# Start-up loads reordered and split, and part of the weights' low-half subtraction moved from GpSimd to the Vector engine

A Trainium2 kernel in raw Bass, reviewed for correctness before it was run.

## The reference

~~~python
import math
import jax, jax.numpy as jnp
from jax import lax
import numpy as np
D_MODEL = 1024
BATCH = 1
SEQ = 512
DEPTH = 1
DEC_BATCH = 1
DEC_SEQ = 256
PAST_LEN = 128
HEAD_DIM = 64
N_HEADS_A = 8
N_HEADS_B = 8
N_KV_B = 2
WIDTH_A = N_HEADS_A * HEAD_DIM
WIDTH_B = N_HEADS_B * HEAD_DIM
KV_WIDTH_B = N_KV_B * HEAD_DIM
MIX_WIDTH = WIDTH_A + WIDTH_B
DILATED_PATTERNS = ((128, 1), (512, 4), (2048, 16))
GRID_W = 64
ROPE_THETA = 10000.0
Q_BLOCK = 128
LN_EPS = 1e-5
RMS_EPS = 1e-6
NEG_BIG = -1e30
DEEPNORM_ALPHA = (2.0 * DEPTH) ** 0.25
DEEPNORM_BETA = (8.0 * DEPTH) ** -0.25
IN_SIZES = (WIDTH_A, WIDTH_A, WIDTH_A, WIDTH_A, WIDTH_B, KV_WIDTH_B, KV_WIDTH_B, WIDTH_B)
IN_WIDTH = 4 * WIDTH_A + 2 * WIDTH_B + 2 * KV_WIDTH_B
IN_SPLITS = tuple(int(v) for v in np.cumsum(IN_SIZES)[:-1])
kernel_name = "hymba_dilated_gqa_axial_encoder"
def _rope_cos_sin(pos, dim):
    inv_freq = 1.0 / (ROPE_THETA ** (jnp.arange(0, dim, 2, dtype=jnp.float32) / dim))
    ang = pos.astype(jnp.float32)[:, None] * inv_freq[None, :]
    ang = jnp.concatenate([ang, ang], axis=-1)
    return jnp.cos(ang), jnp.sin(ang)
def _rope(x, cos, sin):
    xf = x.astype(jnp.float32)
    x1, x2 = jnp.split(xf, 2, axis=-1)
    rot = jnp.concatenate([-x2, x1], axis=-1)
    return (xf * cos[None, :, None, :] + rot * sin[None, :, None, :]).astype(x.dtype)
def _axial_rope(x, row, col):
    half = x.shape[-1] // 2
    cr, sr = _rope_cos_sin(row, half)
    cc, sc = _rope_cos_sin(col, half)
    return jnp.concatenate([_rope(x[..., :half], cr, sr), _rope(x[..., half:], cc, sc)], axis=-1)
def _rms_norm_heads(x, g):
    xf = x.astype(jnp.float32)
    xf = xf * lax.rsqrt(jnp.mean(xf * xf, axis=-1, keepdims=True) + RMS_EPS)
    return (xf * g.astype(jnp.float32)).astype(x.dtype)
def _dilated_attention(q, k, v):
    b, n, h, dh = q.shape
    scale = dh ** -0.5
    nb = n // Q_BLOCK
    qb = q.reshape(b, nb, Q_BLOCK, h, dh).transpose(1, 0, 2, 3, 4)
    starts = jnp.arange(nb, dtype=jnp.int32) * Q_BLOCK
    def block(args):
        q_blk, start = args
        qpos = start + jnp.arange(Q_BLOCK, dtype=jnp.int32)
        lses, outs = [], []
        for window, dil in DILATED_PATTERNS:
            half = window // (2 * dil)
            offs = dil * jnp.arange(-half, half + 1, dtype=jnp.int32)
            kpos = qpos[:, None] + offs[None, :]
            valid = (kpos >= 0) & (kpos < n)
            kidx = jnp.clip(kpos, 0, n - 1)
            kg = k[:, kidx]
            vg = v[:, kidx]
            s = jnp.einsum('bqhd,bqlhd->bhql', q_blk, kg,
                           preferred_element_type=jnp.float32) * scale
            s = jnp.where(valid[None, None], s, NEG_BIG)
            m = jnp.max(s, axis=-1, keepdims=True)
            p = jnp.exp(s - m)
            den = jnp.sum(p, axis=-1, keepdims=True)
            o = jnp.einsum('bhql,bqlhd->bqhd', p, vg.astype(jnp.float32))
            o = o / jnp.transpose(den, (0, 2, 1, 3))
            lse = jnp.transpose((m + jnp.log(den))[..., 0], (0, 2, 1))
            lses.append(lse)
            outs.append(o)
        w = jax.nn.softmax(jnp.stack(lses, axis=0), axis=0)
        out = jnp.sum(w[..., None] * jnp.stack(outs, axis=0), axis=0)
        return out.astype(q.dtype)
    out = lax.map(block, (qb, starts))
    return out.transpose(1, 0, 2, 3, 4).reshape(b, n, h, dh)
def _gqa_attention(q, k, v):
    b, n, hq, dh = q.shape
    hkv = k.shape[2]
    g = hq // hkv
    scale = dh ** -0.5
    nb = n // Q_BLOCK
    qb = q.reshape(b, nb, Q_BLOCK, hkv, g, dh).transpose(1, 0, 2, 3, 4, 5)
    def block(q_blk):
        s = jnp.einsum('bqkgd,bskd->bkgqs', q_blk, k,
                       preferred_element_type=jnp.float32) * scale
        p = jax.nn.softmax(s, axis=-1)
        o = jnp.einsum('bkgqs,bskd->bqkgd', p, v.astype(jnp.float32))
        return o.astype(q.dtype)
    out = lax.map(block, qb)
    return out.transpose(1, 0, 2, 3, 4, 5).reshape(b, n, hq, dh)
def _layer_norm(x, g, b):
    xf = x.astype(jnp.float32)
    mu = jnp.mean(xf, axis=-1, keepdims=True)
    var = jnp.mean(jnp.square(xf - mu), axis=-1, keepdims=True)
    y = (xf - mu) * lax.rsqrt(var + LN_EPS) * g.astype(jnp.float32) + b.astype(jnp.float32)
    return y.astype(x.dtype)
def _layer(x, w_in, w_out, q_norm, k_norm, ln_g, ln_b):
    b, n, _ = x.shape
    rows = n // GRID_W
    pos = jnp.arange(n, dtype=jnp.int32)
    row = jnp.repeat(jnp.arange(rows, dtype=jnp.int32), GRID_W)
    col = jnp.tile(jnp.arange(GRID_W, dtype=jnp.int32), rows)
    h = jnp.einsum('bnd,de->bne', x, w_in)
    qa, ka, va, ga, qb, kb, vb, gb = jnp.split(h, IN_SPLITS, axis=-1)
    cos, sin = _rope_cos_sin(pos, HEAD_DIM)
    qa = _rope(qa.reshape(b, n, N_HEADS_A, HEAD_DIM), cos, sin)
    ka = _rope(ka.reshape(b, n, N_HEADS_A, HEAD_DIM), cos, sin)
    va = va.reshape(b, n, N_HEADS_A, HEAD_DIM)
    out_a = _dilated_attention(qa, ka, va).reshape(b, n, WIDTH_A) * jax.nn.silu(ga)
    qb = _axial_rope(_rms_norm_heads(qb.reshape(b, n, N_HEADS_B, HEAD_DIM), q_norm), row, col)
    kb = _axial_rope(_rms_norm_heads(kb.reshape(b, n, N_KV_B, HEAD_DIM), k_norm), row, col)
    vb = vb.reshape(b, n, N_KV_B, HEAD_DIM)
    out_b = _gqa_attention(qb, kb, vb).reshape(b, n, WIDTH_B) * jax.nn.silu(gb)
    f = jnp.einsum('bne,ed->bnd', jnp.concatenate([out_a, out_b], axis=-1), w_out)
    return _layer_norm(DEEPNORM_ALPHA * x + f, ln_g, ln_b)
def setup_inputs(seed: int = 0) -> dict:
    key = jax.random.key(seed)
    ks = jax.random.split(key, 8)
    x_prompt = jax.random.normal(ks[0], (BATCH, SEQ, D_MODEL), jnp.float32)
    x_sample = jax.random.normal(ks[1], (DEC_BATCH, DEC_SEQ, D_MODEL), jnp.float32)
    col_scale = np.concatenate([
        np.ones(WIDTH_A), np.ones(WIDTH_A), np.full(WIDTH_A, DEEPNORM_BETA), np.ones(WIDTH_A),
        np.ones(WIDTH_B), np.ones(KV_WIDTH_B), np.full(KV_WIDTH_B, DEEPNORM_BETA), np.ones(WIDTH_B),
    ]).astype(np.float32)
    w_in = jax.random.normal(ks[2], (DEPTH, D_MODEL, IN_WIDTH), jnp.float32) * (D_MODEL ** -0.5)
    w_in = w_in * jnp.asarray(col_scale)[None, None, :]
    w_out = jax.random.normal(ks[3], (DEPTH, MIX_WIDTH, D_MODEL), jnp.float32) * (MIX_WIDTH ** -0.5) * DEEPNORM_BETA
    q_norm = 1.0 + 0.02 * jax.random.normal(ks[4], (DEPTH, HEAD_DIM), jnp.float32)
    k_norm = 1.0 + 0.02 * jax.random.normal(ks[5], (DEPTH, HEAD_DIM), jnp.float32)
    ln_g = 1.0 + 0.02 * jax.random.normal(ks[6], (DEPTH, D_MODEL), jnp.float32)
    ln_b = 0.02 * jax.random.normal(ks[7], (DEPTH, D_MODEL), jnp.float32)
    return {"x_prompt": x_prompt, "x_sample": x_sample, "w_in": w_in, "w_out": w_out,
            "q_norm": q_norm, "k_norm": k_norm, "ln_g": ln_g, "ln_b": ln_b}
def reference(x_prompt, x_sample, w_in, w_out, q_norm, k_norm, ln_g, ln_b):
    y_prompt = x_prompt
    y_sample = x_sample
    for i in range(DEPTH):
        y_prompt = _layer(y_prompt, w_in[i], w_out[i], q_norm[i], k_norm[i], ln_g[i], ln_b[i])
        y_sample = _layer(y_sample, w_in[i], w_out[i], q_norm[i], k_norm[i], ln_g[i], ln_b[i])
    return (y_prompt, y_sample)
_drawn_inputs = setup_inputs
def setup_inputs(seed=0):
    import zlib
    import numpy as np
    out = dict(_drawn_inputs(seed))
    spreads = {}
    factors = {'q_norm': 27.684, 'k_norm': 22.899, 'ln_g': 7.48, 'ln_b': 7.843}
    for name, (base, spread) in spreads.items():
        noise = np.random.default_rng([zlib.crc32(name.encode()), seed]).standard_normal(out[name].shape)
        drawn = base * np.exp(spread * noise) if base else spread * noise
        out[name] = __import__('jax').numpy.asarray(drawn.astype(out[name].dtype))
    for name, factor in factors.items():
        out[name] = (out[name] * factor).astype(out[name].dtype)
    return out
~~~

## The kernel before

This version passed the check below.

Parts that the change does not touch are left out, as marked.

~~~python
import math
from contextlib import ExitStack
import numpy as np
import concourse.bass as bass
from concourse import mybir
F32 = mybir.dt.float32
F32R = mybir.dt.float32r
ALU = mybir.AluOpType
ACT = mybir.ActivationFunctionType
AX = mybir.AxisListType
P = 128
D_MODEL = 1024
SEQ, DEC_SEQ = 512, 256
HEAD_DIM = 64
N_HEADS_A, N_HEADS_B, N_KV_B = 8, 8, 2
WIDTH_A, WIDTH_B, KV_WIDTH = N_HEADS_A * HEAD_DIM, N_HEADS_B * HEAD_DIM, N_KV_B * HEAD_DIM
DILATED_PATTERNS = ((128, 1), (512, 4), (2048, 16))
GRID_W = 64
ROPE_THETA = 10000.0
LN_EPS, RMS_EPS = 1e-5, 1e-6
ALPHA = 2.0 ** 0.25
SCALE = HEAD_DIM ** -0.5
NEG_BIG = -1e30
QT = SEQ // P
ST = DEC_SEQ // P
TILES = QT + ST
TOK = TILES * P
KT = D_MODEL // P
CW = 256
HPC = CW // HEAD_DIM
IN_WIDTH = 4 * WIDTH_A + 2 * WIDTH_B + 2 * KV_WIDTH
IN_CHUNKS, OUT_CHUNKS = IN_WIDTH // CW, D_MODEL // CW
COL = dict(qa=0, ka=WIDTH_A, va=2 * WIDTH_A, qb=3 * WIDTH_A, kb=3 * WIDTH_A + WIDTH_B,
           vb=3 * WIDTH_A + WIDTH_B + KV_WIDTH)
H_WIDTH = COL["vb"] + KV_WIDTH
CHUNKS = IN_CHUNKS + OUT_CHUNKS
ORDER = [10, 8, 11, 9, 12, 0, 2, 4, 6, 1, 3, 5, 7]
KEYS_B = 10
ALONE = 3
NORM, ROPE, VALUE, GATE = range(4)
KIND = {8: NORM, 9: NORM, 10: NORM, 11: GATE, 12: GATE, 0: ROPE, 1: ROPE, 2: ROPE, 3: ROPE,
        4: VALUE, 5: VALUE, 6: GATE, 7: GATE}
HOME = {10: COL["kb"], 8: COL["qb"], 9: COL["qb"] + CW, 11: 4, 12: 6, 0: 0, 1: CW, 2: 2 * CW, 3: 3 * CW,
        4: 4 * CW, 5: 5 * CW, 6: 0, 7: 2}
SLICES = KT // 2
RAW = 2
RING = 6
HEADS = N_HEADS_B + N_HEADS_A
UNITS = QT + 1
NU = HEADS * UNITS
GROUPS = QT // 2 + 1
PRING = 4
LAG = 3
STEPS = NU + LAG + 1
SPLIT_STEPS = (73, 75, 77, 79, 80, 81, 82)
OUT_IN_DRAIN = 4
BESIDE = ((0, 3), (5, 9), (55, 44), (62, 50), (65, 52), (72, 54))
MASK_W = (QT - 1) * P + SEQ
C_IDENT, C_MASK = 0, P
C_COSA = C_MASK + MASK_W
C_SINA = C_COSA + QT * HEAD_DIM
C_COSB = C_SINA + QT * HEAD_DIM
C_SINB = C_COSB + QT * HEAD_DIM
C_W = C_SINB + QT * HEAD_DIM
def shape_constants():
    c = np.zeros((P, C_W), np.float32)
    c[:, C_IDENT:C_IDENT + P] = np.eye(P, dtype=np.float32)
    dist = np.arange(P)[:, None] - np.arange(MASK_W)[None, :] + (QT - 1) * P
    count = sum(((dist % dil == 0) & (abs(dist) <= dil * (window // (2 * dil)))).astype(np.int64)
                for window, dil in DILATED_PATTERNS)
    c[:, C_MASK:C_MASK + MASK_W] = np.where(count > 0, np.log(np.maximum(count, 1)) / SCALE, NEG_BIG)
# ... lines 72 to 93 left out
def build(nc, x_prompt, x_sample, w_in, w_out, q_norm, k_norm, ln_g, ln_b, consts, y_prompt, y_sample):
    ctx = ExitStack()
    with ctx:
        def sb(name, shape, dt=F32):
            return ctx.enter_context(nc.sbuf_tensor(name, shape, dt))
        def sem(name):
            return ctx.enter_context(nc.semaphore(name))
        t_hi = sb("t_hi", [P, KT, TOK], F32R)
        t_lo = sb("t_lo", [P, KT, TOK], F32R)
        w_hi = sb("w_hi", [P, RING, 2, CW], F32R)
        w_lo = sb("w_lo", [P, RING, 2, CW], F32R)
        q_st = sb("q_st", [P, 2, TOK], F32R)
        k_hi = sb("k_hi", [P, 2, TOK], F32R)
# ... lines 107 to 112 left out
        mix_t = sb("mix_t", [P, KT, TOK])
        raw = sb("raw", [P, RAW, 2, CW])
        cst = sb("cst", [P, C_W])
        cos_k = sb("cos_k", [P, QT, HEAD_DIM])
        sin_k = sb("sin_k", [P, QT, HEAD_DIM])
# ... lines 118 to 130 left out
        scr = sb("scr", [P, TILES * HPC])
        ident = cst[:, C_IDENT:C_IDENT + P]
        cos_b = cst[:, C_COSB:C_COSB + QT * HEAD_DIM].rearrange("p (t d) -> p t d", d=HEAD_DIM)
        sin_b = cst[:, C_SINB:C_SINB + QT * HEAD_DIM].rearrange("p (t d) -> p t d", d=HEAD_DIM)
        stats = cst[:, C_COSB:C_COSB + TILES * OUT_CHUNKS * 6] \
            .rearrange("p (t c s) -> p t c s", c=OUT_CHUNKS, s=6)
        mv = cst[:, C_SINB:C_SINB + TILES * 2].rearrange("p (t s) -> p t s", s=2)
        lnr = cst[:, C_SINB + TILES * 2:C_SINB + TILES * 6].rearrange("p (t s) -> p t s", s=4)
        def table(at, t):
            k = t if t < QT else t - QT
            return cst[:, at + k * HEAD_DIM:at + (k + 1) * HEAD_DIM]
        bank = [ctx.enter_context(nc.psum_tensor(f"bank{i}", [P, 512], F32)) for i in range(8)]
        acc, s_ps, pt_ps, o_ps, t_ps = bank[0:2], bank[2:4], bank[4:6], bank[6], bank[7]
        x_loaded = [sem(f"x_loaded{t}") for t in range(TILES)]
        consts_loaded = sem("consts_loaded")
        norms_loaded = sem("norms_loaded")
        raw_loaded = [sem(f"raw_loaded{i}") for i in range(RAW)]
        hi_done = sem("w_hi_done")
        lo_done = sem("w_lo_done")
        tables_ready = sem("tables_ready")
        pool_consts = sem("pool_consts")
        xt_written, xt_hi, xt_lo = sem("xt_written"), sem("xt_hi"), sem("xt_lo")
        acc_ready = sem("acc_ready")
        act_evacuated, dve_evacuated = sem("act_evacuated"), sem("dve_evacuated")
        tanh_done = sem("tanh_done")
        products_ready, rope_added = sem("products_ready"), sem("rope_added")
        squared, summed, rstd_ready, normed = sem("squared"), sem("summed"), sem("rstd_ready"), sem("normed")
        pool_step, dve_step = sem("pool_step"), sem("dve_step")
        t_written, t_hi_done, t_lo_done = sem("t_written"), sem("t_hi_done"), sem("t_lo_done")
        v_split, keys_doubled = sem("v_split"), sem("keys_doubled")
        s_ready, s_masked = sem("s_ready"), sem("s_masked")
        exp_done = sem("exp_done")
        pt_ready, pt_hi_done, pt_lo_done = sem("pt_ready"), sem("pt_hi_done"), sem("pt_lo_done")
        pv_done, low_copied = sem("pv_done"), sem("low_copied")
        den_inverted, scaled, mixed = sem("den_inverted"), sem("scaled"), sem("mixed")
        mix_hi, mix_lo_pool, mix_lo_dve = sem("mix_hi"), sem("mix_lo_pool"), sem("mix_lo_dve")
        slice_used = sem("slice_used")
        xres_loaded = sem("xres_loaded")
        ln_loaded = sem("ln_loaded")
        stats_ready, ln_rstd, ln_normed, ln_scaled, y_ready = (
            sem("stats_ready"), sem("ln_rstd"), sem("ln_normed"), sem("ln_scaled"), sem("y_ready"))
        stored = sem("stored")
        block = ctx.enter_context(nc.Block())
        AHEAD = (IN_CHUNKS + 1) * SLICES + RAW
        def kind_of(c):
            return KIND[ORDER[c]] if c < IN_CHUNKS else None
        parts = [2 * (CW // P) if kind_of(c) == GATE else TILES for c in range(CHUNKS)]
        items = [(c, n) for c in range(CHUNKS) for n in range(parts[c])]
        index = {item: i for i, item in enumerate(items)}
        IN_ITEMS = index[(IN_CHUNKS, 0)]
# ... lines 181 to 205 left out
        WIDE = 4
# ... lines 207 to 210 left out
        def chunk_end(list_, w_chunk):
            c = ORDER.index(w_chunk)
            return sum(1 for item in list_ if item[0] <= c)
        def copies_through(w_chunk):
            c = ORDER.index(w_chunk)
            return evac[index[(c, parts[c] - 1)]][1]
        def heads_chunk(j, what):
            if j < N_HEADS_B:
                return {"q": 8 + j // HPC, "k": KEYS_B, "v": KEYS_B}[what]
            return {"q": 0, "k": 2, "v": 4}[what] + (j - N_HEADS_B) // HPC
        def late_tiles(c, n):
            return range(n * TILES // parts[c], (n + 1) * TILES // parts[c])
        def slices_at(c, n):
            at = {1: [0], 3: [1], 5: [2, 3]} if parts[c] == TILES else {0: [0], 2: [1], 3: [2, 3]}
            return [(c + 1) * SLICES + s for s in at.get(n, [])]
        def chunk_source(c):
            if c < IN_CHUNKS:
                w, at, order = w_in, ORDER[c] * CW, list(range(KT))
            else:
                w, at, order = w_out, (c - IN_CHUNKS) * CW, split_order
            return w[:, at:at + CW].rearrange("(k p) n -> p k n", p=P), order
        def x_rows(t):
            return x_prompt[t * P:(t + 1) * P, :] if t < QT else x_sample[(t - QT) * P:(t - QT + 1) * P, :]
        def y_rows(t):
            return y_prompt[t * P:(t + 1) * P, :] if t < QT else y_sample[(t - QT) * P:(t - QT + 1) * P, :]
        own_kv = [j == 0 or head_columns(j)[4] != head_columns(j - 1)[4] for j in range(HEADS)]
        def staging(j):
            return [("q", j)] + ([("k", j)] if own_kv[j] else []) + [("r", j)]
# ... lines 239 to 252 left out
        def groups_at(u):
            v = u - LAG - 1
            return [group_of(v)] if 0 <= v < NU and (v == NU - 1 or group_of(v + 1) != group_of(v)) else []
        def mixed_through(j):
            return GROUPS * (j + 1)
        def transposed_at(u):
            return group_of(u) % 2, u % UNITS % 2
        def norm_heads(c):
            return N_KV_B if ORDER[c] == KEYS_B else HPC
        @block.sync
        def _(sp):
            def load_slice(g):
                if g >= RAW:
                    sp.wait_ge(lo_done, g - RAW + 1)
                c, s = divmod(g, SLICES)
                source, order = chunk_source(c)
                k = order[2 * s]
                sp.dma_start(raw[:, g % RAW, :, :], source[:, k:k + 2, :]) \
                    .then_inc(raw_loaded[g % RAW], 16)
            for t in range(TILES):
                sp.dma_start(h[:, t, 0:D_MODEL], x_rows(t)).then_inc(x_loaded[t], 16)
                if t < RAW:
                    load_slice(t)
            for g in range(RAW, AHEAD):
                load_slice(g)
            sp.wait_ge(t_written, staged[HEADS - 1])
            sp.wait_ge(v_split, HEADS // 2 + N_KV_B)
            for t in range(TILES):
                sp.dma_start(h[:, t, 0:D_MODEL], x_rows(t)).then_inc(xres_loaded, 16)
            for n, src in enumerate((ln_g, ln_b)):
                for k in range(2):
                    sp.dma_start(h[:, 2 * n + k, 2 * WIDTH_A:3 * WIDTH_A],
                                 src[None, k * 512:(k + 1) * 512].to_broadcast([P, 512])).then_inc(ln_loaded, 16)
            for g in range(AHEAD, CHUNKS * SLICES):
                load_slice(g)
            for t in range(TILES):
                for n in range(2):
                    sp.wait_ge(y_ready, 2 * t + n + 1)
                    cols = slice(n * 512, (n + 1) * 512)
                    sp.dma_start(y_rows(t)[:, cols], h[:, t, cols]).then_inc(stored, 16)
            sp.wait_ge(stored, 2 * 16 * TILES)
        @block.tensor
        def _(pe):
            def transpose_batch(dst, pieces):
                for n, src in enumerate(pieces):
                    ins = nc.tensor.transpose(dst[0:src.shape[-1], n * P:(n + 1) * P], src, ident)
                return ins
            def x_transposes(t):
                pe.wait_ge(x_loaded[t], 16)
                for b in range(2):
                    i = 2 * t + b
                    if i >= 2:
                        pe.wait_ge(xt_lo, i - 1)
                    transpose_batch(pt_ps[i % 2], [h[:, t, (4 * b + n) * P:(4 * b + n + 1) * P] for n in range(4)]) \
                        .then_inc(xt_written, 1)
            def accumulate(c, n, m):
                i = index[(c, n)]
                k = chunk_source(c)[1][m]
                g = c * SLICES + m // 2
                out = accumulator(i)
                if m == 0 and last_in_bank(i) >= 0 and out in acc:
                    pe.wait_ge(*evac[last_in_bank(i)])
                if n == 0 and m % 2 == 0:
                    pe.wait_ge(lo_done, g + 1)
                if c == IN_CHUNKS and n == 0:
                    if k >= N_HEADS_A // 2:
                        pe.wait_ge(mix_lo_pool, m + 1)
                    else:
                        pe.wait_ge(mix_lo_dve, m + 1 - N_HEADS_B // 2)
                w_h, w_l = w_hi[:, g % RING, m % 2, :], w_lo[:, g % RING, m % 2, :]
                if kind_of(c) == GATE:
                    e, cols = n // 2, slice(0, SEQ) if n % 2 == 0 else slice(SEQ, TOK)
                    a_hi, a_lo = w_h[:, e * P:(e + 1) * P], w_l[:, e * P:(e + 1) * P]
                    b_hi, b_lo = t_hi[:, k, cols], t_lo[:, k, cols]
                    out = out[:, 0:cols.stop - cols.start]
                else:
# ... lines 329 to 334 left out
                if m == KT - 1:
                    ins.then_inc(acc_ready, 1)
                elif n == parts[c] - 1 and m % 2 == 1:
                    ins.then_inc(slice_used, 1)
            def project(c, n):
                for m in range(KT):
                    accumulate(c, n, m)
            def wide_tile(m):
                if m == 0:
                    pe.wait_ge(s_masked, NU)
                for n in range(WIDE):
                    accumulate(IN_CHUNKS, n, m)
            def t_batch(b):
                n = t_count[b]
                if n:
                    pe.wait_ge(t_lo_done, n)
                qc, kc, _, _, kv, _ = head_columns(b[1])
                if b[0] == "q":
                    pe.wait_ge(rope_added, chunk_end(ropes, heads_chunk(b[1], "q")))
                    pieces = [h[:, t, qc:qc + HEAD_DIM] for t in range(QT)]
                elif b[0] == "k":
                    pe.wait_ge(keys_doubled, kv + 1)
                    pieces = [k_two[:, t, :] for t in range(QT)]
                else:
# ... lines 359 to 362 left out
            def scores(u):
                j, k = divmod(u, UNITS)
                kv = head_columns(j)[4]
                if k == 0:
                    pe.wait_ge(t_lo_done, staged[j])
                if u >= 2:
                    pe.wait_ge(s_masked, u - 1)
                out = s_ps[u % 2]
                q = q_st[:, j % 2, :]
# ... lines 372 to 382 left out
            def prob_transposes(u):
                pe.wait_ge(scaled, u + 1)
                if u >= 2:
                    pe.wait_ge(pt_lo_done, u - 1)
                transpose_batch(pt_ps[u % 2], [prob[:, u % PRING, n * P:(n + 1) * P] for n in range(4)]) \
                    .then_inc(pt_ready, 1)
            def values(g):
                j, k = divmod(g, GROUPS)
                kv = head_columns(j)[4]
                if k == 0:
                    pe.wait_ge(v_split, kv + 1)
                if g:
                    pe.wait_ge(mixed, g)
                u = UNITS * j + 2 * k
                sample = k == GROUPS - 1
                pe.wait_ge(pt_lo_done, u + (1 if sample else 2))
                base, keys = (QT, ST) if sample else (0, QT)
                o = o_ps[:, 0:2 * P].rearrange("p (t q) -> p t q", t=2)
                for n in range(keys):
                    if sample:
                        hi, lo = (a[:, g % 2, 0, :].rearrange("p (t n q) -> p t n q", n=ST, q=P)[:, :, n, :]
                                  for a in (p_hi, p_lo))
                    else:
                        hi, lo = (a[:, g % 2, :, n * P:(n + 1) * P] for a in (p_hi, p_lo))
                    v = v_st[:, kv % 2, base + n, :]
                    passes = [(o, v, hi), (o[0:HEAD_DIM], v[:, 0:HEAD_DIM], lo)]
                    last = n == keys - 1
                    for out, lhs, rhs in passes[::-1] if last else passes:
                        ins = nc.tensor.matmul(out, lhs, rhs, start=(n == 0 and rhs is hi), stop=(last and rhs is hi))
                ins.then_inc(pv_done, 1)
            pe.wait_ge(consts_loaded, 16)
            x_transposes(0)
            for t in range(TILES):
                if t + 1 < TILES:
                    x_transposes(t + 1)
                pe.wait_ge(xt_lo, 2 * t + 2)
                project(0, t)
            for c in range(1, ALONE):
                for n in range(parts[c]):
                    project(c, n)
            for b, item in zip(first, first_items):
                t_batch(b)
                project(*item)
# ... lines 426 to 438 left out
            for m in range(OUT_IN_DRAIN, KT):
                wide_tile(m)
            for c in range(IN_CHUNKS, CHUNKS):
                for n in range(WIDE if c == IN_CHUNKS else 0, parts[c]):
                    project(c, n)
        def t_destination(b):
            j = b[1]
            kv = head_columns(j)[4]
            if b[0] == "q":
                return [(0, SEQ, q_st[0:HEAD_DIM, j % 2, 0:SEQ])]
            if b[0] == "k":
                return [(0, SEQ, k_hi[:, kv % 2, 0:SEQ])]
            out = [(0, DEC_SEQ, q_st[0:HEAD_DIM, j % 2, SEQ:TOK])]
            if own_kv[j]:
                out.append((DEC_SEQ, 2 * DEC_SEQ, k_hi[:, kv % 2, SEQ:TOK]))
            return out
        @block.scalar
        def _(act):
            act.dma_start(cst[:], consts[:, :]).then_inc(consts_loaded, 16)
            act.dma_start(norms[:, 0, :], q_norm[None, :].to_broadcast([P, HEAD_DIM])).then_inc(norms_loaded, 16)
            act.dma_start(norms[:, 1, :], k_norm[None, :].to_broadcast([P, HEAD_DIM])).then_inc(norms_loaded, 16)
            def weights_high(g):
                act.wait_ge(raw_loaded[g % RAW], 16 * (g // RAW + 1))
                if g >= RING:
                    c, s = divmod(g - RING, SLICES)
                    if s < SLICES - 1:
                        act.wait_ge(slice_used, (SLICES - 1) * c + s + 1)
                    else:
                        act.wait_ge(acc_ready, index[(c, parts[c] - 1)] + 1)
                nc.scalar.activation(w_hi[:, g % RING, :, :], raw[:, g % RAW, :, :], ACT.Copy).then_inc(hi_done, 1)
            def x_high(t):
                for b in range(2):
                    i = 2 * t + b
                    act.wait_ge(xt_written, i + 1)
                    nc.scalar.activation(t_hi[:, 4 * b:4 * b + 4, t * P:(t + 1) * P],
                                         pt_ps[i % 2][:].rearrange("p (n q) -> p n q", n=4), ACT.Copy) \
                        .then_inc(xt_hi, 1)
            def evacuate(c, n):
                i = index[(c, n)]
                kind = kind_of(c)
                if kind == ROPE:
                    return
                act.wait_ge(acc_ready, i + 1)
                if kind == GATE:
                    m = gates.index((c, n))
                    w = SEQ if n % 2 == 0 else DEC_SEQ
                    if m >= 1:
                        act.wait_ge(dve_evacuated, m)
                    if n == 0:
                        act.wait_ge(summed, TILES * sum(1 for d in norm_chunks if d < c))
                    nc.scalar.activation(tanh[:, 0:w], acc[i % 2][:, 0:w], ACT.Tanh, scale=0.5) \
                        .then_inc(tanh_done, 1)
# ... lines 491 to 493 left out
            def t_high(b):
                n = t_count[b]
                act.wait_ge(t_written, n + 1)
                if b[0] in ("q", "k"):
                    j = b[1]
                    if j >= 2:
                        act.wait_ge(s_ready, UNITS * (j - 1))
                for a, z, dst in t_destination(b):
                    ins = nc.scalar.activation(dst, t_ps[0:dst.shape[0], a:z], ACT.Copy)
                ins.then_inc(t_hi_done, 1)
            def exps(u):
                j, k = divmod(u, UNITS)
                act.wait_ge(s_masked, u + 1)
                rows = [(k, 0, SEQ)] if k < QT else [(QT + t, t * DEC_SEQ, (t + 1) * DEC_SEQ) for t in range(ST)]
                for t, a, z in rows:
# ... lines 509 to 512 left out
            def prob_high(u):
                act.wait_ge(pt_ready, u + 1)
                if group_of(u) >= 2:
                    act.wait_ge(pv_done, group_of(u) - 1)
                slot, place = transposed_at(u)
                nc.scalar.activation(p_hi[:, slot, place, :], pt_ps[u % 2][:], ACT.Copy).then_inc(pt_hi_done, 1)
            def copy_low(g):
                act.wait_ge(pv_done, g + 1)
                rows = head_rows(g // GROUPS)
                nc.scalar.activation(o_lo[rows, :], o_ps[HEAD_DIM:P, 0:2 * P], ACT.Copy).then_inc(low_copied, 1)
            def split_mixed(n):
                e = split_order[n]
                if n == 0:
                    act.wait_ge(acc_ready, IN_ITEMS)
                j = 2 * e - N_HEADS_A if e >= N_HEADS_A // 2 else 2 * e + N_HEADS_B
                act.wait_ge(mixed, mixed_through(j + 1))
                nc.scalar.activation(t_hi[:, e, :], mix_t[:, e, :], ACT.Copy).then_inc(mix_hi, 1)
            for g in range(2):
# ... lines 531 to 568 left out
            for t in range(TILES):
                act.wait_ge(ln_rstd, t + 1)
                r = h[:, t, 0:D_MODEL]
                nc.scalar.activation(r, r, ACT.Identity, scale=lnr[:, t, 0:1], bias=lnr[:, t, 1:2]) \
                    .then_inc(ln_normed, 1)
        @block.vector
        def _(dve):
            links = [0]
            def after(ins):
                links[0] += 1
                ins.then_inc(dve_step, 1)
                dve.wait_ge(dve_step, links[0])
            def swap_halves(out, in_, tab, heads, block_w):
                n = HEAD_DIM // block_w
# ... lines 583 to 590 left out
            def heads_of(ap):
                return ap.rearrange("p (m d) -> p m d", d=HEAD_DIM)
            def x_low(t):
                for b in range(2):
                    i = 2 * t + b
                    dve.wait_ge(xt_hi, i + 1)
                    at = t_hi[:, 4 * b:4 * b + 4, t * P:(t + 1) * P]
                    nc.vector.tensor_tensor(t_lo[:, 4 * b:4 * b + 4, t * P:(t + 1) * P],
                                            pt_ps[i % 2][:].rearrange("p (n q) -> p n q", n=4),
                                            at.bitcast(F32), ALU.subtract).then_inc(xt_lo, 1)
            def rotate(src, cos, sin, heads, block_w, n):
                if n >= 2:
                    dve.wait_ge(rope_added, n - 1)
                nc.vector.tensor_tensor(heads_of(tmp_c[:, n % 2, 0:heads * HEAD_DIM]), heads_of(src),
                                        cos[:, None, :].to_broadcast([P, heads, HEAD_DIM]), ALU.mult)
                ins = swap_halves(tmp_s[:, n % 2, 0:heads * HEAD_DIM], src, sin, heads, block_w)
                ins.then_inc(products_ready, 1)
            def sums(c, t):
                i = norm_chunks.index(c)
                n = i * TILES + t
                dve.wait_ge(squared, n + 1)
                m = norm_heads(c)
                nc.vector.reduce_sum(ssq[:, i % 2, t, 0:m], heads_of(squares[:, n % 2, 0:m * HEAD_DIM]), axis=AX.X) \
                    .then_inc(summed, 1)
            def norm_and_rotate(c, t):
                cos, sin = (cos_k, sin_k) if ORDER[c] == KEYS_B else (cos_b, sin_b)
                m = norm_heads(c)
                i = norm_chunks.index(c)
                dve.wait_ge(rstd_ready, i + 1)
                at = HOME[ORDER[c]]
                src = h[:, t, at:at + m * HEAD_DIM]
# ... lines 622 to 626 left out
            def evacuate(c, n):
                i = index[(c, n)]
                if kind_of(c) == GATE:
                    m = gates.index((c, n))
                    cols = slice(0, SEQ) if n % 2 == 0 else slice(SEQ, TOK)
                    w = cols.stop - cols.start
                    dve.wait_ge(tanh_done, m + 1)
                    nc.vector.scalar_tensor_tensor(
                        out=mix_t[:, HOME[ORDER[c]] + n // 2, cols], in0=tanh[:, 0:w], scalar=1.0,
                        in1=acc[i % 2][:, 0:w], op0=ALU.add, op1=ALU.mult).then_inc(dve_evacuated, 1)
                elif kind_of(c) == ROPE:
                    dve.wait_ge(acc_ready, i + 1)
                    rotate(acc[i % 2][:, 0:CW], table(C_COSA, n), table(C_SINA, n), HPC, HEAD_DIM,
                           ropes.index((c, n)))
            def mask_max(u):
                j, k = divmod(u, UNITS)
                is_a = head_columns(j)[5]
                dve.wait_ge(s_ready, u + 1)
                if u >= PRING:
                    dve.wait_ge(pt_ready, u - PRING + 1)
                rows = [(k, 0, SEQ)] if k < QT else [(QT + t, t * DEC_SEQ, (t + 1) * DEC_SEQ) for t in range(ST)]
                for t, a, z in rows:
                    if is_a:
                        m0 = C_MASK + (QT - 1 - (t if t < QT else t - QT)) * P
                        mask = cst[:, m0:m0 + z - a]
                    else:
                        mask = zero[:].to_broadcast([P, z - a])
                    ins = nc.vector.tensor_tensor_reduce(
                        out=prob[:, u % PRING, a:z], in0=s_ps[u % 2][:, a:z], in1=mask, scale=-SCALE,
                        scalar=-NEG_BIG, op0=ALU.add, op1=ALU.min, accum_out=nmax[:, j % 2, t:t + 1])
                ins.then_inc(s_masked, 1)
            def prob_low(u):
                dve.wait_ge(pt_hi_done, u + 1)
                slot, place = transposed_at(u)
                nc.vector.tensor_tensor(p_lo[:, slot, place, :], pt_ps[u % 2][:], p_hi[:, slot, place, :].bitcast(F32),
                                        ALU.subtract).then_inc(pt_lo_done, 1)
            def t_low(b):
                n = t_count[b]
                dve.wait_ge(t_hi_done, n + 1)
                for a, z, dst in t_destination(b):
                    if b[0] == "k" or a:
                        kv = head_columns(b[1])[4]
                        lo = k_lo[:, kv % 2, 0:SEQ] if b[0] == "k" else k_lo[:, kv % 2, SEQ:TOK]
                        ins = nc.vector.tensor_tensor(lo, t_ps[:, a:z], dst.bitcast(F32), ALU.subtract)
                    else:
                        low = q_st[HEAD_DIM:P, b[1] % 2, 0:SEQ] if b[0] == "q" else \
                            q_st[HEAD_DIM:P, b[1] % 2, SEQ:TOK]
                        ins = nc.vector.tensor_tensor(low, t_ps[0:HEAD_DIM, a:z], dst.bitcast(F32), ALU.subtract)
                ins.then_inc(t_lo_done, 1)
            def invert(u):
                j, k = divmod(u, UNITS)
                t = slice(k, k + 1) if k < QT else slice(QT, TILES)
                dve.wait_ge(exp_done, u + 1)
                nc.vector.reciprocal(den[:, j % 2, t], den[:, j % 2, t]).then_inc(den_inverted, 1)
            def mix(g):
                j, k = divmod(g, GROUPS)
                rows = head_rows(j)
                dve.wait_ge(low_copied, g + 1)
                o = o_lo[rows, :]
                after(nc.vector.tensor_tensor(o, o_ps[0:HEAD_DIM, 0:2 * P], o, ALU.add))
                gate = mix_t[rows, head_columns(j)[3], 2 * P * k:2 * P * (k + 1)]
                nc.vector.tensor_tensor(gate, o, gate, ALU.mult).then_inc(mixed, 1)
            def mixed_low(n):
                e = split_order[n]
                dve.wait_ge(mix_hi, n + 1)
                nc.vector.tensor_tensor(t_lo[:, e, :], mix_t[:, e, :], t_hi[:, e, :].bitcast(F32), ALU.subtract) \
                    .then_inc(mix_lo_dve, 1)
            nc.vector.memset(zero[:], 0.0)
            nc.vector.memset(half[:], -0.5).then_inc(pool_consts, 1)
            dve.wait_ge(consts_loaded, 16)
            dve.wait_ge(norms_loaded, 32)
            for w, cos, sin in ((1, cos_k[:], sin_k[:]), (0, cos_b, sin_b)):
                g = norms[:, w, :]
                nc.vector.tensor_tensor(cos, cos_b, g[:, None, :].to_broadcast([P, QT, HEAD_DIM]), ALU.mult)
                q = HEAD_DIM // 4
                for k in range(4):
                    o = k ^ 1
                    nc.vector.tensor_tensor(sin[:, :, k * q:(k + 1) * q], sin_b[:, :, k * q:(k + 1) * q],
                                            g[:, None, o * q:(o + 1) * q].to_broadcast([P, QT, q]), ALU.mult) \
                        .then_inc(tables_ready, 1)
                dve.wait_ge(tables_ready, 4 if w else 8)
            x_low(0)
            for t in range(1, TILES):
                x_low(t)
                sums(0, t - 1)
            sums(0, TILES - 1)
            def after_projection(c, n):
                if kind_of(c) == NORM:
                    sums(c, n)
                if kind_of(c - 1) == NORM:
                    for t in late_tiles(c, n):
                        norm_and_rotate(c - 1, t)
                evacuate(c, n)
            for c in range(1, ALONE):
                for n in range(parts[c]):
                    after_projection(c, n)
            for b, item in zip(first, first_items):
                t_low(b)
                after_projection(*item)
            for u in range(STEPS):
# ... lines 727 to 741 left out
            def residual(c, t):
                i = index[(IN_CHUNKS + c, t)]
                r = h[:, t, c * CW:(c + 1) * CW]
                dve.wait_ge(acc_ready, i + 1)
                after(nc.vector.scalar_tensor_tensor(out=r, in0=r, scalar=ALPHA, in1=accumulator(i)[:, 0:CW],
                                                     op0=ALU.mult, op1=ALU.add))
                nc.vector.bn_stats(stats[:, t, c, :], r).then_inc(dve_evacuated, 1)
                if c == OUT_CHUNKS - 1:
                    dve.wait_ge(*evac[i])
                    nc.vector.bn_aggr(mv[:, t, :], stats[:, t, :, :]).then_inc(stats_ready, 1)
            def affine(t):
                dve.wait_ge(ln_normed, t + 1)
                r = h[:, t, 0:512]
                after(nc.vector.tensor_tensor(r, r, h[:, 0, 2 * WIDTH_A:3 * WIDTH_A], ALU.mult))
                nc.vector.tensor_tensor(r, r, h[:, 2, 2 * WIDTH_A:3 * WIDTH_A], ALU.add).then_inc(y_ready, 1)
                dve.wait_ge(ln_scaled, t + 1)
                r = h[:, t, 512:D_MODEL]
                nc.vector.tensor_tensor(r, r, h[:, 3, 2 * WIDTH_A:3 * WIDTH_A], ALU.add).then_inc(y_ready, 1)
            dve.wait_ge(xres_loaded, 16 * TILES)
            dve.wait_ge(ln_loaded, 64)
            for c in range(OUT_CHUNKS):
                for t in range(TILES):
                    residual(c, t)
                    if c == OUT_CHUNKS - 1 and t >= 2:
                        affine(t - 2)
            for t in range(TILES - 2, TILES):
                affine(t)
        @block.gpsimd
        def _(pool):
            links = [0]
            def after(ins):
                links[0] += 1
                ins.then_inc(pool_step, 1)
                pool.wait_ge(pool_step, links[0])
            def inverse_root(out, v, y, power):
                after(nc.gpsimd.tensor_tensor(y, v, power, ALU.pow))
                return newton(out, v, y)
            def newton(out, v, y):
                after(nc.gpsimd.tensor_tensor(out, y, y, ALU.mult))
                after(nc.gpsimd.tensor_tensor(out, out, v, ALU.mult))
                after(nc.gpsimd.tensor_scalar(out, out, -0.5, 1.5, ALU.mult, ALU.add))
                return nc.gpsimd.tensor_tensor(out, out, y, ALU.mult)
            def weights_low(g):
                pool.wait_ge(hi_done, g + 1)
                nc.gpsimd.tensor_tensor(w_lo[:, g % RING, :, :], raw[:, g % RAW, :, :],
                                        w_hi[:, g % RING, :, :].bitcast(F32), ALU.subtract).then_inc(lo_done, 1)
            def square(c, t):
                n = norm_chunks.index(c) * TILES + t
                m = norm_heads(c)
                pool.wait_ge(*evac[index[(c, t)]])
                if t == 0:
                    before = sum(1 for g in gates if g[0] < c)
                    if before:
                        pool.wait_ge(dve_evacuated, before)
                if n >= 2:
                    pool.wait_ge(summed, n - 1)
                at = HOME[ORDER[c]]
                src = h[:, t, at:at + m * HEAD_DIM]
# ... lines 800 to 825 left out
            def split_values(j):
# ... lines 827 to 834 left out
                nc.gpsimd.tensor_tensor(v_st[:, kv % 2, :, HEAD_DIM:2 * HEAD_DIM], src, hi.bitcast(F32),
                                        ALU.subtract).then_inc(v_split, 1)
            def double_keys(j):
                kc, kv, is_a = head_columns(j)[1], *head_columns(j)[4:6]
# ... lines 839 to 921 left out
def kernel(**inputs):
# ... lines 923 to 936 left out
    args = [nc.dram_tensor(n, a.shape, F32, kind="ExternalInput").ap() for n, a in arrays.items()]
    args += [nc.dram_tensor(n, (s, D_MODEL), F32, kind="ExternalOutput").ap()
# ... lines 939 to 943 left out
~~~

## The change

The change shortens the start of the kernel. The first token tile is loaded in two halves and the identity is loaded apart from the other constants, so the first transposes can begin early. The bulk of the constants moves to the sync queue behind the first tiles and weight slices. For the first four weight chunks the odd slices' low parts are computed on the Vector engine instead of GpSimd, with one completion semaphore per engine and `low_taken(g)` giving the right semaphore and count for each slice.

~~~diff
--- before.py
+++ after.py
@@ -49,8 +49,10 @@
 UNITS = QT + 1
 NU = HEADS * UNITS
 GROUPS = QT // 2 + 1
 PRING = 4
+CONSTS_AFTER = 2
+DVE_LOW_CHUNKS = (0, 1, 2, 3)
 LAG = 3
 STEPS = NU + LAG + 1
 SPLIT_STEPS = (73, 75, 77, 79, 80, 81, 82)
 OUT_IN_DRAIN = 4
@@ -141,13 +143,13 @@
             return cst[:, at + k * HEAD_DIM:at + (k + 1) * HEAD_DIM]
         bank = [ctx.enter_context(nc.psum_tensor(f"bank{i}", [P, 512], F32)) for i in range(8)]
         acc, s_ps, pt_ps, o_ps, t_ps = bank[0:2], bank[2:4], bank[4:6], bank[6], bank[7]
         x_loaded = [sem(f"x_loaded{t}") for t in range(TILES)]
-        consts_loaded = sem("consts_loaded")
+        x_half_loaded, ident_loaded, consts_loaded = sem("x_half_loaded"), sem("ident_loaded"), sem("consts_loaded")
         norms_loaded = sem("norms_loaded")
         raw_loaded = [sem(f"raw_loaded{i}") for i in range(RAW)]
         hi_done = sem("w_hi_done")
-        lo_done = sem("w_lo_done")
+        w_lo_pool, w_lo_dve = sem("w_lo_pool"), sem("w_lo_dve")
         tables_ready = sem("tables_ready")
         pool_consts = sem("pool_consts")
         xt_written, xt_hi, xt_lo = sem("xt_written"), sem("xt_hi"), sem("xt_lo")
         acc_ready = sem("acc_ready")
@@ -222,8 +224,12 @@
             return range(n * TILES // parts[c], (n + 1) * TILES // parts[c])
         def slices_at(c, n):
             at = {1: [0], 3: [1], 5: [2, 3]} if parts[c] == TILES else {0: [0], 2: [1], 3: [2, 3]}
             return [(c + 1) * SLICES + s for s in at.get(n, [])]
+        def on_dve(g):
+            return g % 2 == 1 and (g // SLICES in DVE_LOW_CHUNKS)
+        def low_taken(g):
+            return (w_lo_dve if on_dve(g) else w_lo_pool), sum(1 for s in range(g + 1) if on_dve(s) == on_dve(g))
         def chunk_source(c):
             if c < IN_CHUNKS:
                 w, at, order = w_in, ORDER[c] * CW, list(range(KT))
             else:
@@ -262,18 +268,22 @@
         @block.sync
         def _(sp):
             def load_slice(g):
                 if g >= RAW:
-                    sp.wait_ge(lo_done, g - RAW + 1)
+                    sp.wait_ge(*low_taken(g - RAW))
                 c, s = divmod(g, SLICES)
                 source, order = chunk_source(c)
                 k = order[2 * s]
                 sp.dma_start(raw[:, g % RAW, :, :], source[:, k:k + 2, :]) \
                     .then_inc(raw_loaded[g % RAW], 16)
-            for t in range(TILES):
+            sp.dma_start(h[:, 0, 0:D_MODEL // 2], x_rows(0)[:, 0:D_MODEL // 2]).then_inc(x_half_loaded, 16)
+            sp.dma_start(h[:, 0, D_MODEL // 2:D_MODEL], x_rows(0)[:, D_MODEL // 2:D_MODEL]).then_inc(x_loaded[0], 16)
+            for t in range(1, TILES):
+                if t <= RAW:
+                    load_slice(t - 1)
                 sp.dma_start(h[:, t, 0:D_MODEL], x_rows(t)).then_inc(x_loaded[t], 16)
-                if t < RAW:
-                    load_slice(t)
+                if t == CONSTS_AFTER:
+                    sp.dma_start(cst[:, P:C_W], consts[:, P:C_W]).then_inc(consts_loaded, 16)
             for g in range(RAW, AHEAD):
                 load_slice(g)
             sp.wait_ge(t_written, staged[HEADS - 1])
             sp.wait_ge(v_split, HEADS // 2 + N_KV_B)
@@ -297,10 +307,10 @@
                 for n, src in enumerate(pieces):
                     ins = nc.tensor.transpose(dst[0:src.shape[-1], n * P:(n + 1) * P], src, ident)
                 return ins
             def x_transposes(t):
-                pe.wait_ge(x_loaded[t], 16)
                 for b in range(2):
+                    pe.wait_ge(x_half_loaded if t == b == 0 else x_loaded[t], 16)
                     i = 2 * t + b
                     if i >= 2:
                         pe.wait_ge(xt_lo, i - 1)
                     transpose_batch(pt_ps[i % 2], [h[:, t, (4 * b + n) * P:(4 * b + n + 1) * P] for n in range(4)]) \
@@ -312,9 +322,9 @@
                 out = accumulator(i)
                 if m == 0 and last_in_bank(i) >= 0 and out in acc:
                     pe.wait_ge(*evac[last_in_bank(i)])
                 if n == 0 and m % 2 == 0:
-                    pe.wait_ge(lo_done, g + 1)
+                    pe.wait_ge(*low_taken(g))
                 if c == IN_CHUNKS and n == 0:
                     if k >= N_HEADS_A // 2:
                         pe.wait_ge(mix_lo_pool, m + 1)
                     else:
@@ -409,9 +419,9 @@
                     last = n == keys - 1
                     for out, lhs, rhs in passes[::-1] if last else passes:
                         ins = nc.tensor.matmul(out, lhs, rhs, start=(n == 0 and rhs is hi), stop=(last and rhs is hi))
                 ins.then_inc(pv_done, 1)
-            pe.wait_ge(consts_loaded, 16)
+            pe.wait_ge(ident_loaded, 16)
             x_transposes(0)
             for t in range(TILES):
                 if t + 1 < TILES:
                     x_transposes(t + 1)
@@ -453,9 +463,9 @@
                 out.append((DEC_SEQ, 2 * DEC_SEQ, k_hi[:, kv % 2, SEQ:TOK]))
             return out
         @block.scalar
         def _(act):
-            act.dma_start(cst[:], consts[:, :]).then_inc(consts_loaded, 16)
+            act.dma_start(cst[:, 0:P], consts[:, 0:P]).then_inc(ident_loaded, 16)
             act.dma_start(norms[:, 0, :], q_norm[None, :].to_broadcast([P, HEAD_DIM])).then_inc(norms_loaded, 16)
             act.dma_start(norms[:, 1, :], k_norm[None, :].to_broadcast([P, HEAD_DIM])).then_inc(norms_loaded, 16)
             def weights_high(g):
                 act.wait_ge(raw_loaded[g % RAW], 16 * (g // RAW + 1))
@@ -685,15 +695,23 @@
                 o = o_lo[rows, :]
                 after(nc.vector.tensor_tensor(o, o_ps[0:HEAD_DIM, 0:2 * P], o, ALU.add))
                 gate = mix_t[rows, head_columns(j)[3], 2 * P * k:2 * P * (k + 1)]
                 nc.vector.tensor_tensor(gate, o, gate, ALU.mult).then_inc(mixed, 1)
+            def weights_low(g):
+                if on_dve(g):
+                    dve.wait_ge(hi_done, g + 1)
+                    nc.vector.tensor_tensor(w_lo[:, g % RING, :, :], raw[:, g % RAW, :, :],
+                                            w_hi[:, g % RING, :, :].bitcast(F32), ALU.subtract).then_inc(w_lo_dve, 1)
             def mixed_low(n):
                 e = split_order[n]
                 dve.wait_ge(mix_hi, n + 1)
                 nc.vector.tensor_tensor(t_lo[:, e, :], mix_t[:, e, :], t_hi[:, e, :].bitcast(F32), ALU.subtract) \
                     .then_inc(mix_lo_dve, 1)
             nc.vector.memset(zero[:], 0.0)
             nc.vector.memset(half[:], -0.5).then_inc(pool_consts, 1)
+            x_low(0)
+            for g in range(SLICES):
+                weights_low(g)
             dve.wait_ge(consts_loaded, 16)
             dve.wait_ge(norms_loaded, 32)
             for w, cos, sin in ((1, cos_k[:], sin_k[:]), (0, cos_b, sin_b)):
                 g = norms[:, w, :]
@@ -704,14 +722,17 @@
                     nc.vector.tensor_tensor(sin[:, :, k * q:(k + 1) * q], sin_b[:, :, k * q:(k + 1) * q],
                                             g[:, None, o * q:(o + 1) * q].to_broadcast([P, QT, q]), ALU.mult) \
                         .then_inc(tables_ready, 1)
                 dve.wait_ge(tables_ready, 4 if w else 8)
-            x_low(0)
             for t in range(1, TILES):
                 x_low(t)
+                for g in slices_at(0, t):
+                    weights_low(g)
                 sums(0, t - 1)
             sums(0, TILES - 1)
             def after_projection(c, n):
+                for g in slices_at(c, n):
+                    weights_low(g)
                 if kind_of(c) == NORM:
                     sums(c, n)
                 if kind_of(c - 1) == NORM:
                     for t in late_tiles(c, n):
@@ -761,8 +782,11 @@
             dve.wait_ge(ln_loaded, 64)
             for c in range(OUT_CHUNKS):
                 for t in range(TILES):
                     residual(c, t)
+                    for g in slices_at(c, t):
+                        if g >= AHEAD - RAW and g < CHUNKS * SLICES:
+                            weights_low(g)
                     if c == OUT_CHUNKS - 1 and t >= 2:
                         affine(t - 2)
             for t in range(TILES - 2, TILES):
                 affine(t)
@@ -781,11 +805,13 @@
                 after(nc.gpsimd.tensor_tensor(out, out, v, ALU.mult))
                 after(nc.gpsimd.tensor_scalar(out, out, -0.5, 1.5, ALU.mult, ALU.add))
                 return nc.gpsimd.tensor_tensor(out, out, y, ALU.mult)
             def weights_low(g):
+                if on_dve(g):
+                    return
                 pool.wait_ge(hi_done, g + 1)
                 nc.gpsimd.tensor_tensor(w_lo[:, g % RING, :, :], raw[:, g % RAW, :, :],
-                                        w_hi[:, g % RING, :, :].bitcast(F32), ALU.subtract).then_inc(lo_done, 1)
+                                        w_hi[:, g % RING, :, :].bitcast(F32), ALU.subtract).then_inc(w_lo_pool, 1)
             def square(c, t):
                 n = norm_chunks.index(c) * TILES + t
                 m = norm_heads(c)
                 pool.wait_ge(*evac[index[(c, t)]])
~~~

## The check

The check is the build for the chip, then a run in the instruction-level simulator with its race detector on. The run must end, and the outputs must be finite and agree with the reference within bounds. The ways it can end:

A. it passes
B. a data race: two accesses to the same memory (SBUF, PSUM or DRAM) that nothing orders, a PSUM bank conflict among them
C. a semaphore race: a wait that different increments can meet, or an increment or clear that is not ordered with a wait and can change what the wait sees
D. deadlock or hang: instructions wait on each other for ever, whether the build finds the cycle, the simulator stops, or the run times out
E. NaN or inf turns up in an output or on the way
F. wrong values: finite, but they differ from the reference by more than the check allows
G. a read of memory that was never written or still holds another tile's data, or an access out of bounds
H. the build refuses the kernel: no space, an operand or instruction that the hardware rules do not allow, or a check of the builder such as low-precision accumulation
I. the chip stops the program with an error

## The review, before the run

**Counts for the split semaphore (first risk).** `on_dve(g)` holds for g = 1, 3, 5, 7, 9, 11, 13, 15.

The Vector engine issues 1 and 3 from `for g in range(SLICES)`. It issues 5 and 7 from `slices_at(0, t)` at t = 3 and 5, then 9 and 11 at (1,3) and (1,5). Chunk 2 is a gate chunk with 4 parts, so 13 and 15 come at (2,2) and (2,3). That is every odd slice once, in ascending order.

GpSimd skips exactly those. At g = 16 `low_taken` asks `w_lo_pool` for 17 − 8 = 9, and GpSimd has then incremented for 0, 2, …, 14 and 16, which is nine. `load_slice(17)` asks `w_lo_dve` for 8, its final value. In `residual`, `slices_at` reaches at most 19, below `AHEAD - RAW` = 56, so that call is inert. Each semaphore has one incrementing engine, so no wait can be met by a foreign increment.

**Raw slots.** Slot g % 2 is reloaded after `low_taken(g - RAW)`, which has the same parity. That low pass waited `hi_done >= g - 1`, so the ScalarE read is covered too.

**Ring slots `w_hi`/`w_lo`.** `weights_low(g)` waits `hi_done`. `weights_high(g)` waited on `slice_used` or `acc_ready` for g − 6, and those matmuls waited on the low pass of g − 6. This also orders the writer handover, such as GpSimd's g = 17 over the Vector engine's g = 11 in slot 5. TensorE visits every g in order at n == 0, so waiting only for the owner of slice g loses nothing.

**Deadlock.** This place deserves the least trust, because the Vector engine now blocks on `hi_done` and parts of the ScalarE and GpSimd programs are not shown.
- Start: `x_low(0)` now precedes `weights_low(1)` and `weights_low(3)`. It releases the tile 1 transposes. Slice 3 needs `w_lo_dve >= 1`, already given. Slice 2, earlier on the sync queue, needs GpSimd's slice 0. TensorE must finish `project(0, 0)` before tile 2's transposes, so ScalarE cannot need a later `x_low` before slice 3.
- t = 5: `weights_low(7)` needs `slice_used >= 2` from `project(0, 5)` at m = 3. That needs `x_low(5)`, which comes first, and ScalarE's evacuation of (0,3).
- (1,5): slice 11 needs `slice_used >= 5` from `project(1, 5)`, which needs no later Vector work. Its raw load sits behind slice 10, which needs GpSimd's slice 8, due at (1,1).
- (2,3): slice 15 needs `slice_used >= 8` from `project(2, 3)`, hence `dve_evacuated >= 2`. A tanh of (2,3) issued first would need 3. Both are reached in earlier Vector iterations. The load of slice 14, ahead of it, needs GpSimd's slice 12 from (2,0).

The remaining doubt is a hidden GpSimd start-up wait on `tables_ready`, which would close a cycle. Nothing shown needs one: the tables are read by the Vector engine, and GpSimd's constants come through `pool_consts`, incremented before any new wait.

**Constants.** `cst[:, 0:P]` and `cst[:, P:C_W]` are disjoint, and `C_MASK` is P. TensorE reads only `ident` and waits `ident_loaded`. The Vector engine still waits `consts_loaded` before the tables and masks. The sync queue issues that load after slices 0 and 1, which have no wait.

**First tile.** Batch b = 0 reads columns 0–511 after `x_half_loaded`. Batch b = 1 reads 512–1023 after `x_loaded[0]`. `t == b == 0` selects only the first batch. Later writers of `h` follow through TensorE's results.

**PSUM.** Moving `x_low(0)` leaves the order `xt_written`, `xt_hi`, `xt_lo` over `pt_ps` intact, and `xt_lo` still rises twice per tile.

**Operands and numerics.** The Vector subtraction uses GpSimd's shapes and an F32R output, as `x_low` already does. Both SBUF inputs start at partition 0. The difference is computed in fp32, so values should not move. Three more semaphores are a small addition against the 256 on the core, of which some are reserved.

Chances: A 0.92, B 0.02, C 0.01, D 0.03, E 0.002, F 0.008, G 0.003, H 0.005, I 0.002.

Forecast: A.

## The result

The version passed the check.

## An earlier try

An earlier version of this change deadlocked:

~~~text
DeadlockException: Deadlock detected!
simulate(): machine quiescent with 56 timeline(s) still parked — deadlock:
  core 0 I-189: parked on SemWait { wait: SyncWait { sync_type: semaphore, id: 114, ant_name: Some("w_lo_dve"), wait_mode: sem_ge_imm, wait_value: Some(9), wait_reg: None }, receive_overhead_ns: 0 }
  core 0 I-3698: parked on DeviceAcquire { device: Engine { engine: PE, component: WAIT_STAGE }, role: OTHER, parts: DeviceParts { mask: 65535, mode: 0 } }
  core 0 I-3698: parked on SemWait { wait: SyncWait { sync_type: semaphore, id: 114, ant_name: Some("w_lo_dve"), wait_mode: sem_ge_imm, wait_value: Some(9), wait_reg: None }, receive_overhead_ns: 29 }
  core 0 I-3699: parked on DeviceAcquire { device: Engine { engine: PE, component: WAIT_STAGE }, role: OTHER, parts: DeviceParts { mask: 65535, mode: 0 } }
  core 0 I-3700: parked on DeviceAcquire { device: Engine { engine: PE, component: WAIT_STAGE }, role: OTHER, parts: DeviceParts { mask: 65535, mode: 0 } }
  core 0 I-3701: parked on DeviceAcquire { device: Engine { engine: PE, component: WAIT_STAGE }, role: OTHER, parts: DeviceParts { mask: 65535, mode: 0 } }
[cut]
~~~

From that version to this one:

~~~diff
--- before.py
+++ after.py
@@ -45,19 +45,19 @@
 SLICES = KT // 2
 RAW = 2
 RING = 6
 HEADS = N_HEADS_B + N_HEADS_A
 UNITS = QT + 1
 NU = HEADS * UNITS
 GROUPS = QT // 2 + 1
 PRING = 4
 CONSTS_AFTER = 2
-DVE_LOW_CHUNKS = (0, 1, 2, 3, 14, 15, 16)
+DVE_LOW_CHUNKS = (0, 1, 2, 3)
 LAG = 3
 STEPS = NU + LAG + 1
 SPLIT_STEPS = (73, 75, 77, 79, 80, 81, 82)
 OUT_IN_DRAIN = 4
 BESIDE = ((0, 3), (5, 9), (55, 44), (62, 50), (65, 52), (72, 54))
 MASK_W = (QT - 1) * P + SEQ
 C_IDENT, C_MASK = 0, P
 C_COSA = C_MASK + MASK_W
 C_SINA = C_COSA + QT * HEAD_DIM
~~~

## Which parts matter

Each of these was run through the same check:

- the change without its part at lines 413 to 457 (from `pe.wait_ge(consts_loaded, 16)`) of the kernel before: failed with a data race ("RaceCondition: Single-core race (core 0) / WRITE(cst) without proper synchronization with prior op WRITE(cst) that updates consts_loaded to 16, but this WRITE only waited on consts_loaded >= 0. Both are SDMA packets (numbered per (queue, engine) ring, over the whole run, in the order their producers registered them): prior is packets on HWDGE queue of Activation (qActDynamicHW) engines 0,1,2,3,4,5,6,7,8,9,10,11,12,13,14,15 (#0 on engine 0); current is packets on HWDGE queue of SP (qSPDynamicHW) engines 0,1,2,3,4,5,6,7,8,9,10,11,12,13,14,15 (#6 on engine ")

## Why

**Each odd slice has one issuer, and the earlier try decides this point.** In the passing version `DVE_LOW_CHUNKS = (0, 1, 2, 3)` makes `on_dve(g)` true for 1, 3, 5, 7, 9, 11, 13 and 15. The Vector engine issues 1 and 3 from `for g in range(SLICES)`, 5 and 7 from `slices_at(0, t)`, 9 and 11 during chunk 1, and 13 and 15 during the four-part gate chunk 2. GpSimd returns early for exactly those slices. `w_lo_dve` ends at 8, and no wait asks for more.

The earlier try also listed chunks 14, 15 and 16. Slice 57 is then the ninth Vector slice, so `low_taken(57)` is `(w_lo_dve, 9)`, the parked value.

The only place after the input chunks shown to issue Vector low passes is the loop beside `residual(c, t)`. It calls `slices_at(c, t)` with c from 0 to 3, where c counts output chunks but `slices_at` takes a chunk counted from the start. It yields at most 19, and `if g >= AHEAD - RAW` (56) drops everything. GpSimd skips slice 57 as well.

In code order TensorE reaches `pe.wait_ge(*low_taken(g))` at m = 2 of the first tile of chunk 14. No engine's program, as far as shown, holds the increment it waits for. The other timeline parked on 9 (I-189) fits the sync queue's `load_slice(59)`, the only other wait in the code shown that asks for this value, though its engine is not printed. With the tuple shortened, the odd slices 57 to 67 go back to GpSimd, and that loop still issues nothing. Calling `slices_at(IN_CHUNKS + c, t)` with the longer tuple is not run.

**One semaphore per engine.** The old `lo_done` counted completions in slice order from a single engine. Two engines incrementing it could reach a count while the slice meant was still unfinished. `low_taken` pairs each slice with its issuer's semaphore and that issuer's own count. Keeping one semaphore for both is not run.

**Constants: the ablated run decides.** The change loads `cst[:, 0:P]` on the ScalarE queue and `cst[:, P:C_W]` on the sync queue. The column ranges are disjoint. Without the part from `pe.wait_ge(consts_loaded, 16)` on, the ScalarE queue still writes all of `cst` while the sync queue writes its tail. The detector reported two unordered writes of `cst`. So, with no wait between the two loads, the added sync load needs the ScalarE load narrowed.

**First tile halves.** Batch 0 reads columns 0 to 511 after `x_half_loaded`, and batch 1 reads the rest after `x_loaded[0]`. The halves carry separate semaphores. One semaphore for both with a wait of 16 could be met by a mixture of the two loads, a hazard the Trainium skill's page "DMA: Bandwidth & Descriptors" describes. Not run.

**Weight buffers.** `raw[:, g % RAW]` is reloaded only after `low_taken(g - RAW)`. That low pass waited for `hi_done`, so ScalarE's read is also finished. A `w_lo` slot is rewritten after `hi_done`, and the matching `weights_high(g)` waited for TensorE to finish slice g − 6.

**Start-up order.** `x_low(0)` stands before the new Vector waits on `hi_done`. It releases the tile 1 transposes, which TensorE issues before `project(0, 0)`. Whether moving it behind those waits would hang depends on ScalarE's order, which is left out. Not run.

The evidence does not show the speed of this version, nor which of the start-up reorderings are needed beyond the `cst` part.

## On a chip

The pass settles ordering in the simulator, not the time gained. The Trainium skill's page "SBUF — State Buffer" says a Vector instruction with two SBUF inputs contends with a GpSimd instruction that reads SBUF, so the two halves of the low pass may block each other on a chip. Nothing shown measures this kernel on a chip.

## The review in hindsight

The review was right, and the deciding step was listing every slice given to the Vector engine with its issuing place and then the semaphore counts: "That is every odd slice once, in ascending order." The pass bears that out.

It also noted of the output loop that "`slices_at` reaches at most 19, below `AHEAD - RAW` = 56, so that call is inert." That is exact and enough for this version. The earlier try shows how much rested on it: with chunks 14 to 16 in the tuple the same inert call leaves slice 57 without an issuer. The review did not add that the call passes c where the chunk number is `IN_CHUNKS + c`, so it is safe only while the tuple stays clear of chunks 14 to 16. This does not affect the verdict.

Its remaining doubt, a hidden start-up cycle through GpSimd, was named with the evidence against it, and the run closes it.

On the constants it compared the column ranges, 0 to P and P to `C_W`. The ablated run shows that this was the right comparison, since the overlapping form races.

## What to carry to other kernels

When work is divided between two engines by a predicate, list for each index who skips it and which call issues it; an index that one engine skips and no other issues leaves its waiter parked for ever, or, if later indices still increment the semaphore, lets one of them meet the wait in its place. Check that helpers indexed by chunk are called with the same numbering in every loop, and that a filter does not quietly empty a loop. When a load is split over two queues, narrow the original load as well, or order the two overlapping writes with a wait.
